# A change to a kernel

A Trainium2 kernel in Tile for eight cores. Each change is traced through the code before it is run; then its result is given, and at the end why.

## The inputs

From the reference program:

~~~python
D_MODEL = 1024
BATCH = 1
SEQ = 128
DEPTH = 2
DEC_BATCH = 1
DEC_SEQ = 128
PAST_LEN = 128
GRID_W = 64
N_EVEN = (DEPTH + 1) // 2
N_ODD = DEPTH // 2
POOL_WINDOWS = (2, 4, 8, 16)
POOL_GROUPS = 4
POOL_GROUP_DIM = D_MODEL // 8
POOL_DIM = POOL_GROUPS * POOL_GROUP_DIM
HEAD_DIM = 64
N_Q_HEADS = (D_MODEL // 2) // HEAD_DIM
N_KV_HEADS = 2
Q_PER_KV = N_Q_HEADS // N_KV_HEADS
Q_DIM = N_Q_HEADS * HEAD_DIM
KV_DIM = N_KV_HEADS * HEAD_DIM
ATTN_WINDOW = 128
ATTN_BLOCK = 128
ATTN_SCALE = HEAD_DIM ** -0.5
ROPE_BASE = 10000.0
ROPE_AXIS_DIM = HEAD_DIM // 2
IN_AB = POOL_DIM + Q_DIM + 2 * KV_DIM
MIX_AB = POOL_DIM + Q_DIM
CONV_DIM = D_MODEL
CONV_WIDTH = 31
N_GROUPS = 4
EXPERTS_PER_GROUP = 4
N_EXPERTS = N_GROUPS * EXPERTS_PER_GROUP
TOP_K_IN_GROUP = 2
EXPERT_HIDDEN = D_MODEL // 2
EPS = 1e-6
NEG_BIG = -1e30
kernel_name = "hybrid_pool_swa_conformer_hmoe_dit_step"
~~~

The reference program's inputs, by name, type and shape, before any split over the cores:

~~~text
x_prompt: bfloat16 [1, 128, 1024]
x_sample: bfloat16 [1, 128, 1024]
cache_k: bfloat16 [1, 1, 128, 2, 64]
cache_v: bfloat16 [1, 1, 128, 2, 64]
c: bfloat16 [1, 1024]
c_ctx: bfloat16 [1024]
w_ada: bfloat16 [2, 1024, 6144]
b_ada: bfloat16 [2, 6144]
norm_mix_g: bfloat16 [2, 1024]
norm_ffn_g: bfloat16 [2, 1024]
w_in_ab: bfloat16 [1, 1024, 1280]
pool_w: bfloat16 [1, 4, 128, 128]
pool_scale: bfloat16 [1, 512]
attn_sink: bfloat16 [1, 8]
w_out_ab: bfloat16 [1, 1024, 1024]
conv_w1: bfloat16 [1, 1024, 2048]
conv_b1: bfloat16 [1, 2048]
conv_dw: bfloat16 [1, 31, 1024]
conv_dw_b: bfloat16 [1, 1024]
conv_ln_g: bfloat16 [1, 1024]
conv_ln_b: bfloat16 [1, 1024]
conv_w2: bfloat16 [1, 1024, 1024]
conv_b2: bfloat16 [1, 1024]
router_grp: bfloat16 [2, 1024, 4]
router_exp: bfloat16 [2, 4, 1024, 4]
moe_w1: bfloat16 [2, 16, 1024, 512]
moe_w3: bfloat16 [2, 16, 1024, 512]
moe_w2: bfloat16 [2, 16, 512, 1024]
final_g: bfloat16 [1024]
~~~

## The kernel

This version passes the check below.

~~~python
import numpy as np
import ml_dtypes
from concourse import mybir
import concourse.bass as bass
BF = mybir.dt.bfloat16
F32 = mybir.dt.float32
I32 = mybir.dt.int32
A = mybir.AluOpType
AF = mybir.ActivationFunctionType
AX = mybir.AxisListType
ALL = ("core_a", "core_b", "hbm")
EPS = 1e-6
C = 64
def input_shard_spec():
    return {
        "c": (None, ALL),
        "c_ctx": (ALL,),
        "w_ada": (None, ALL, None),
        "cache_k": (None, None, None, "core_a", None),
        "cache_v": (None, None, None, "core_a", None),
        "pool_w": (None, ("core_a", "core_b"), None, "hbm"),
        "pool_scale": (None, ALL),
        "attn_sink": (None, ALL),
        "conv_dw": (None, None, ALL),
        "conv_dw_b": (None, ALL),
        "moe_w1": (None, ALL, None, None),
        "moe_w3": (None, ALL, None, None),
        "moe_w2": (None, ALL, None, None),
    }
def _tables():
    n = np.arange(128)
    inv = 10000.0 ** (-np.arange(0, 32, 2, dtype=np.float32) / np.float32(32))
    def tab(p):
        ang = p[:, None].astype(np.float32) * inv[None, :].astype(np.float32)
        ang = np.concatenate([ang, ang], axis=-1)
        return np.cos(ang), np.sin(ang)
    cr, sr = tab(n // 64)
    cc, sc = tab(n % 64)
    cos = np.concatenate([cr, cc], axis=-1).T
    sin = np.concatenate([sr, sc], axis=-1).T
    f = np.zeros((128, 256), np.float32)
    f[:, 0:128] = np.concatenate([cos * 0.125, cos], 0)
    f[:, 128:256] = np.concatenate([sin * 0.125, sin], 0)
    b = np.zeros((128, 512), np.float32)
    b[:, 0:128] = np.eye(128)
    b[:, 128:256] = (n[:, None] < n[None, :]) - 1000.0 * np.eye(128)
    b[:, 256:512] = np.arange(256)[None, :]
    m = np.zeros((4, 128, 128), np.float32)
    for g, w in enumerate((2, 4, 8, 16)):
        lo = w // 2
        hi = w - lo - 1
        for t in range(128):
            s, e = max(t - lo, 0), min(t + hi + 1, 128)
            m[g, s:e, t] = 1.0 / (e - s)
            m[g, t, t] -= 1.0
    return f, b.astype(ml_dtypes.bfloat16), m.astype(ml_dtypes.bfloat16)
def kernel(tc, ins, outs):
    nc = tc.nc
    E = mybir.EngineType
    pid = nc.partition_id()
    with tc.sbuf_pool(name="sb", bufs=1) as sb, tc.psum_pool(name="pp", bufs=1) as pp:
        with tc.manual_schedule(engines={E.PE, E.DVE, E.Activation, E.SP}):
            _body(tc, ins, outs, pid, sb, pp)
def _body(tc, ins, outs, pid, sb, pp):
    nc = tc.nc
    G = [list(range(8))]
    V, S, P, D = nc.vector, nc.scalar, nc.tensor, nc.sync
    tf, tb, tm = _tables()
    tabf = nc.inline_tensor(tf, name="tabf")
    tabb = nc.inline_tensor(tb, name="tabb")
    tabm = nc.inline_tensor(tm, name="tabm")
    SYNC = mybir.DependencyInfo(mybir.DependencyClass.Sync, mybir.DependencyReason.DATA)
    def p1(dt=F32, cols=512):
        return pp.tile([128, cols], dt, name="p1", tag="p1", bufs=8)
    def T(shape, dt, name, tag=None, bufs=1):
        return sb.tile(shape, dt, name=name, tag=tag or name, bufs=bufs)
    def B4(shape, name):
        return sb.tile(shape, BF, name=name, tag="b4", bufs=3)
    stream = []
    gates, held = {}, []
    def big(out, in_, lag=4, gate=None):
        i = D.dma_start(out=out, in_=in_)
        if len(stream) >= lag:
            tc.add_manual_dep(i.ins, stream[-lag].ins.name, SYNC, reason="throttle")
        if gate:
            held.append((i, gate))
        stream.append(i)
    block = {}
    def open_block(outs_, n):
        block["ctx"] = tc.collective(replica_groups=G, shared_outs=outs_, sems=n)
        block["cc"] = block["ctx"].__enter__()
        block["k"] = 0
    def close_block():
        block["ctx"].__exit__(None, None, None)
    def exchange(out, in_, pat, sizes=None, form="repeat", wait=True):
        cc = block["cc"]
        sem = cc.sems[block["k"]]
        block["k"] += 1
        inc = cc.remote_dma_broadcast_einops(out, in_, remote_sem=sem, sizes=sizes, **{form: pat})
        if not wait:
            return lambda: cc.wait_inc(sem, inc, acquire=[out])
        cc.wait_inc(sem, inc, acquire=[out])
    def RB(shape, name, tag, dt=BF):
        return sb.tile(shape, dt, name=name, tag=tag, bufs=1)
    LN_SET, SILU_SET = "natural_log_exp_and_others", "silu_and_others"
    S.preload_act_table_set("exp_and_others")
    cs_raw = T([128, 2], BF, "cs_raw")
    D.dma_start(out=cs_raw[:, 0:1], in_=ins["c_ctx"][:].unsqueeze(1))
    S.dma_start(out=cs_raw[:, 1:2], in_=ins["c"][:].rearrange("o p -> p o"))
    wada = [T([128, 6144], BF, "wada0", tag="wada")]
    xtok = B4([128, 2, 1024], "xtok")
    big(wada[0][:, 0:1024], ins["w_ada"][0, :, 0:1024], 99)
    big(wada[0][:, 1024:2048], ins["w_ada"][0, :, 1024:2048], 99)
    big(xtok[:, 0], ins["x_prompt"][0], 99)
    big(xtok[:, 1], ins["x_sample"][0], 99)
    cb = T([128, 512], BF, "cb")
    D.dma_start(out=cb[:], in_=tabb[:])
    identb, umat = cb[:, 0:128], cb[:, 128:256]
    bada = T([128, 2, 6, 8], BF, "bada")
    D.dma_start(out=bada[:, 0], in_=ins["b_ada"][0].rearrange("(c p j) -> p c j", c=6, j=8))
    gvec = T([128, 6, 8], BF, "gvec")
    D.dma_start(out=gvec[:, 0:2], in_=ins["norm_mix_g"].rearrange("l (p j) -> p l j", j=8))
    wz = T([128, 8, 320], BF, "wz", tag="wz")
    wkv = T([128, 8, 256], BF, "wkv")
    w_in = ins["w_in_ab"][0].rearrange("(p k) f -> p k f", k=8)
    ckt = T([128, 64], BF, "ckt")
    cvt = T([128, 64], BF, "cvt")
    wpool = T([128, 64], BF, "wpool")
    mg = T([128, 128], BF, "mg")
    scraw = T([128, 1], BF, "scraw")
    sinkb = T([1, 1], BF, "sinkb")
    xown = T([32, 1024], BF, "xown", tag="t2", bufs=3)
    rraw = T([128, 2, 5, 32], BF, "rraw")
    cf = T([128, 256], F32, "cf")
    cosT, sinT = cf[:, 0:128], cf[:, 128:256]
    V.memset(scraw[:], 1.0)
    big(wkv[:, 0:4], w_in[:, 0:4, 1024:1280], 99, gate="m0a")
    big(wkv[:, 4:8], w_in[:, 4:8, 1024:1280], 99)
    big(wz[:, :, 0:64], w_in[:, :, bass.ds(pid * 64 + 512, 64)], 99)
    big(wz[:, 0:4, 192:320], w_in[:, 0:4, bass.ds((pid // 2) * 128, 128)])
    big(wz[:, 4:8, 192:320], w_in[:, 4:8, bass.ds((pid // 2) * 128, 128)])
    D.dma_start(out=ckt[:], in_=ins["cache_k"][0, 0, :, 0, :])
    big(wada[0][:, 2048:3072], ins["w_ada"][0, :, 2048:3072])
    D.dma_start(out=cf[:], in_=tabf[:])
    D.dma_start(out=sinkb[:], in_=ins["attn_sink"][:])
    big(wada[0][:, 3072:4096], ins["w_ada"][0, :, 3072:4096])
    D.dma_start(out=mg[:], in_=tabm[bass.ds(pid // 2, 1), :, :].rearrange("o p f -> (o p) f"))
    big(wada[0][:, 4096:5120], ins["w_ada"][0, :, 4096:5120])
    D.dma_start(out=cvt[:], in_=ins["cache_v"][0, 0, :, 0, :])
    big(wada[0][:, 5120:6144], ins["w_ada"][0, :, 5120:6144])
    D.dma_start(out=wpool[:], in_=ins["pool_w"][0, 0])
    wo = T([128, 1024], BF, "wo")
    big(wo[0:64], ins["w_out_ab"][0, bass.ds(pid * 64, 64), :])
    D.dma_start(out=scraw[0:64, :], in_=ins["pool_scale"][0].unsqueeze(1))
    big(wo[64:128], ins["w_out_ab"][0, bass.ds(pid * 64 + 512, 64), :])
    vrow = T([50, 128], BF, "vrow")
    small = [
        lambda: D.dma_start(out=xown[0:16, :], in_=ins["x_prompt"][0, bass.ds(pid * 16, 16), :]),
        lambda: D.dma_start(out=xown[16:32, :], in_=ins["x_sample"][0, bass.ds(pid * 16, 16), :]),
        lambda: D.dma_start(out=gvec[:, 2:4], in_=ins["norm_ffn_g"].rearrange("l (p j) -> p l j", j=8)),
        lambda: D.dma_start(out=rraw[:, 0, 0], in_=ins["router_grp"][0].rearrange("(p k) e -> p (k e)", k=8)),
        lambda: D.dma_start(out=rraw[:, 0, 1:5], in_=ins["router_exp"][0].rearrange("g (p k) e -> p g (k e)", k=8)),
        lambda: D.dma_start(out=vrow[16:47, :], in_=ins["conv_dw"][0]),
        lambda: D.dma_start(out=vrow[0:8, :], in_=ins["conv_ln_g"][0].rearrange("(k p) -> k p", p=128)),
        lambda: D.dma_start(out=vrow[8:16, :], in_=ins["conv_ln_b"][0].rearrange("(k p) -> k p", p=128)),
        lambda: D.dma_start(out=vrow[47:48, :], in_=ins["conv_dw_b"][:]),
        lambda: D.dma_start(out=vrow[48:50, :], in_=ins["conv_b1"][0].rearrange("(h c) -> h c", h=2)[:, bass.ds(pid * 128, 128)]),
        lambda: D.dma_start(out=bada[:, 1], in_=ins["b_ada"][1].rearrange("(c p j) -> p c j", c=6, j=8)),
    ]
    w1t, w3t, w2t = {}, {}, {}
    def load_moe(l, gate):
        w1t[l] = T([128, 2, 8, 512], BF, f"moe_w1_{l}")
        w3t[l] = T([128, 2, 8, 512], BF, f"moe_w3_{l}")
        for e in range(2):
            for nm, t in (("moe_w1", w1t[l]), ("moe_w3", w3t[l])):
                for q in range(4):
                    big(t[:, e, 2 * q:2 * q + 2], ins[nm][l, e].rearrange("(p k) f -> p k f", k=8)[:, 2 * q:2 * q + 2],
                        gate=gate.get(e * 8 + (nm == "moe_w3") * 4 + q))
                    if small:
                        small.pop(0)()
    def load_w2(l, gate):
        w2t[l] = T([128, 2, 4, 1024], BF, f"moe_w2_{l}", tag="moe_w2")
        for q in range(4):
            for e in range(2):
                big(w2t[l][:, e, q], ins["moe_w2"][l, e].rearrange("(k p) n -> p k n", p=128)[:, q], gate=gate if q + e == 0 else None)
    load_moe(0, {7: "m0b"})
    wada.append(T([128, 6144], BF, "wada1", tag="wada"))
    def load_wada1(a, b):
        for q in range(a, b):
            big(wada[1][:, q * 1024:(q + 1) * 1024], ins["w_ada"][1, :, q * 1024:(q + 1) * 1024])
    load_wada1(0, 2)
    load_w2(0, "h2_0")
    load_wada1(2, 6)
    wc1 = T([128, 8, 2, 128], BF, "wc1", tag="wz")
    for h in range(2):
        big(wc1[:, :, h], ins["conv_w1"][0].rearrange("(p k) f -> p k f", k=8)[:, :, bass.ds(pid * 128 + 1024 * h, 128)])
    D.dma_start(out=gvec[:, 5], in_=ins["conv_b2"][0].rearrange("(p j) -> p j", j=8))
    D.dma_start(out=rraw[:, 1, 0], in_=ins["router_grp"][1].rearrange("(p k) e -> p (k e)", k=8))
    D.dma_start(out=rraw[:, 1, 1:5], in_=ins["router_exp"][1].rearrange("g (p k) e -> p g (k e)", k=8))
    wc2 = T([128, 8, 1024], BF, "wc2")
    for q in range(8):
        big(wc2[:, q], ins["conv_w2"][0, q * 128:(q + 1) * 128, :], gate="yr1" if q == 2 else None)
    D.dma_start(out=gvec[:, 4], in_=ins["final_g"][:].rearrange("(p j) -> p j", j=8))
    def warm(n):
        pw = p1()
        for _ in range(n):
            P.matmul(pw[:], lhsT=onesw[:, 0:128], rhs=onesw[:], start=True, stop=True)
    ones_mean = T([128, 128], BF, "ones_mean")
    V.memset(ones_mean[:], 1.0 / 1024)
    onesw = T([128, 512], BF, "onesw")
    V.memset(onesw[:], 1.0)
    ones_b = onesw[:, 0:128]
    warm(6)
    epst = T([128, 1], F32, "epst")
    V.memset(epst[:], EPS)
    def bc16(ap):
        return ap.rearrange("p j s -> p (j s)").unsqueeze(2).broadcast_to([128, ap.shape[1] * 2, 16])
    def v3(ap):
        return ap.rearrange("p j (s t) -> p (j s) t", s=2)
    def bcj(ap, n=8):
        return ap.unsqueeze(1).broadcast_to([128, n, 32])
    def rs_lnexp(out, in_, parts, scale=1.0):
        S.activation(out, in_, AF.Ln, bias=epst[0:parts, 0:1], scale=scale)
        S.activation(out, out, AF.Exp, scale=-0.5)
    th_c = T([128, 2], F32, "th_c")
    S.activation(th_c[:], cs_raw[:], AF.Tanh, scale=0.5)
    S.preload_act_table_set(LN_SET)
    csf = T([128, 2], F32, "csf")
    V.scalar_tensor_tensor(out=csf[:], in0=th_c[:], scalar=1.0, in1=cs_raw[:], op0=A.add, op1=A.mult)
    cs = T([128, 2], BF, "cs")
    V.tensor_scalar(out=cs[:], in0=csf[:], scalar1=0.5, scalar2=None, op0=A.mult)
    mods = T([128, 2, 6, 8, 2], F32, "mods")
    class Mod:
        def __init__(self, l, c0, c1, nm):
            self.l, self.c0, self.c1, self.nm, self.n = l, c0, c1, nm, (c1 - c0) * 16
            self.allp = RB([128, 9, self.n], nm + "_all", "mall" + nm[-1], F32)
            self.out = self.allp[:, 0:8]
        def bias(self):
            V.tensor_copy(self.allp[:, 8].rearrange("p (c s) -> p c s", s=2),
                          bada[:, self.l, self.c0:self.c1].rearrange("p c j -> p (c j)").unsqueeze(2).broadcast_to([128, self.n // 2, 2]))
        def mm(self):
            l, c0, n = self.l, self.c0, self.n
            self.pm = p1()
            wv = wada[l][:].rearrange("k (c p j) -> k c j p", c=6, j=8)
            for ci in range(c0, self.c1):
                for j in range(8):
                    i = (ci - c0) * 8 + j
                    P.matmul(self.pm[:, 2 * i:2 * i + 2], lhsT=wv[:, ci, j, :], rhs=cs[:], start=True, stop=True)
            part = T([128, n], F32, self.nm + "_part")
            gates[self.nm] = V.tensor_copy(part[:], self.pm[:, 0:n])
            exchange(self.out, part[:], "R p f -> S p R f")
        def red(self):
            V.tensor_reduce(out=mods[:, self.l, self.c0:self.c1].rearrange("p c j s -> p (c j s)"),
                            in_=self.allp[:].rearrange("p r f -> p f r"), axis=AX.X, op=A.add)
    def scale_of(l, chunk, gi, nm):
        t = T([128, 8, 2], F32, nm)
        V.scalar_tensor_tensor(out=t[:], in0=mods[:, l, chunk], scalar=1.0,
                               in1=gvec[:, gi].unsqueeze(2).broadcast_to([128, 8, 2]), op0=A.add, op1=A.mult)
        return t
    m0a, m0g, m0b = Mod(0, 0, 2, "m0a"), Mod(0, 2, 3, "m0g"), Mod(0, 3, 6, "m0b")
    yr0 = RB([128, 8, 256], "yr0", "ra")
    htok0 = RB([128, 2, 1024], "htok0", "rb")
    gat0 = RB([128, 2, 18], "gat0", "gat", F32)
    open_block([m0a.out, m0g.out, yr0[:], m0b.out, htok0[:], gat0[:]], 6)
    m0a.mm()
    m0a.bias()
    warm(5)
    ssq = T([128, 2], F32, "ssq")
    junk = B4([128, 2, 1024], "junk")
    rst0 = T([128, 2], F32, "rst0")
    xn = B4([128, 2, 1024], "xn")
    S.activation(junk[:, 0], xtok[:, 0], AF.Square, accum_out=ssq[:, 0:1])
    V.scalar_tensor_tensor(out=junk[:, 1], in0=xtok[:, 1], scalar=1.0, in1=xtok[:, 1], op0=A.mult, op1=A.mult, accum_out=ssq[:, 1:2])
    pst = []
    for s in range(2):
        rs_lnexp(rst0[:, s:s + 1], ssq[:, s:s + 1], 128, 1.0 / 1024)
        V.tensor_scalar(out=xn[:, s], in0=xtok[:, s], scalar1=rst0[:, s:s + 1], scalar2=None, op0=A.mult)
        pst.append([p1(BF, 512), p1(BF, 512)])
        xv = xn[:, s].rearrange("t (p j) -> t j p", j=8)
        for j in range(8):
            P.transpose(pst[s][j // 4][:, (j % 4) * 128:(j % 4 + 1) * 128], xv[:, j, :], identb)
    S.copy(wz[:, :, 64:192].rearrange("p k (x d) -> p k x d", x=2),
           wkv[:].rearrange("p k (x h d) -> p k x h d", x=2, h=2)[:, :, :, bass.ds(pid // 4, 1), :].rearrange("p k x o d -> p k x (o d)"))
    wrot = T([128, 8, 128], BF, "wrot", tag="t2", bufs=3)
    zv = wz[:, :, 0:128].rearrange("p k (b h d) -> p k b h d", h=2, d=16)
    rv = wrot[:].rearrange("p k (b h d) -> p k b h d", h=2, d=16)
    warm(2)
    m0a.red()
    A1 = scale_of(0, 1, 0, "A1")
    hT = B4([128, 2, 8, 128], "hT")
    psqk, psva = [p1(), None], [p1(), None]
    for s in range(2):
        for jj, j in enumerate((0, 4, 1, 5, 2, 6, 3, 7)):
            o, i = hT[:, s, j], pst[s][j // 4][:, (j % 4) * 128:(j % 4 + 1) * 128]
            if j >= 4:
                S.activation(o, i, AF.Identity, scale=A1[:, j, s:s + 1], bias=mods[:, 0, 0, j, s:s + 1])
            else:
                V.tensor_scalar(out=o, in0=i, scalar1=A1[:, j, s:s + 1], scalar2=mods[:, 0, 0, j, s:s + 1], op0=A.mult, op1=A.add)
            if s == 1 and jj == 0:
                V.tensor_scalar(out=rv[:, :, :, 0, :], in0=zv[:, :, :, 1, :], scalar1=-1.0, scalar2=None, op0=A.mult)
                V.tensor_copy(rv[:, :, :, 1, :], zv[:, :, :, 0, :])
                psqk[1], psva[1], psrot = p1(), p1(), p1()
            f, l = jj == 0, jj == 7
            P.matmul(psqk[s][:, 0:128], lhsT=wz[:, j, 0:128], rhs=o, start=f, stop=l)
            if s == 1:
                P.matmul(psrot[:, 0:128], lhsT=wrot[:, j, :], rhs=o, start=f, stop=l)
            P.matmul(psva[s][:, 0:192], lhsT=o, rhs=wz[:, j, 128:320], start=f, stop=l)
    psc = p1(BF, 1024)
    P.transpose(psc[0:64, 0:128], ckt[:], identb)
    kcT = T([64, 128], BF, "kcT")
    S.copy(kcT[:], psc[0:64, 0:128])
    ones1 = T([1, 128], F32, "ones1")
    V.memset(ones1[:], 1.0)
    sink1 = T([1, 1], F32, "sink1")
    S.copy(sink1[:], sinkb[:])
    qT = T([64, 2, 128], BF, "qT")
    kT = T([64, 2, 128], BF, "kT")
    r1 = T([128, 128], F32, "r1")
    r2 = T([128, 128], F32, "r2")
    atok = T([128, 2, 128], BF, "atok")
    vtok = T([128, 2, 64], BF, "vtok")
    S.mul(qT[:, 0], psqk[0][0:64, 0:128], 0.125)
    S.copy(kT[:, 0], psqk[0][64:128, 0:128])
    S.copy(atok[:, 0], psva[0][:, 64:192])
    S.copy(vtok[:, 0], psva[0][:, 0:64])
    V.tensor_tensor(out=r1[:], in0=psqk[1][:, 0:128], in1=cosT, op=A.mult)
    V.tensor_tensor(out=r2[:], in0=psrot[:, 0:128], in1=sinT, op=A.mult)
    V.tensor_tensor(out=qT[:, 1], in0=r1[0:64, :], in1=r2[0:64, :], op=A.add)
    V.tensor_tensor(out=kT[:, 1], in0=r1[64:128, :], in1=r2[64:128, :], op=A.add)
    pss = [p1(), p1()]
    P.matmul(pss[0][:, 128:129], lhsT=ones1[:], rhs=sink1[:], start=True, stop=True)
    P.matmul(pss[1][:, 256:257], lhsT=ones1[:], rhs=sink1[:], start=True, stop=True)
    P.matmul(pss[0][:, 0:128], lhsT=qT[:, 0], rhs=kT[:, 0], start=True, stop=True)
    P.matmul(pss[1][:, 128:256], lhsT=qT[:, 1], rhs=kcT[:], start=True, stop=True)
    P.matmul(pss[1][:, 0:128], lhsT=qT[:, 1], rhs=kT[:, 1], start=True, stop=True)
    nm = T([128, 2], F32, "nm")
    pr = T([128, 386], F32, "pr", tag="t2", bufs=3)
    den = T([128, 2], F32, "den")
    rden = T([128, 2], F32, "rden")
    prn = T([128, 384], BF, "prn")
    V.reduce_max(out=nm[:, 0:1], in_=pss[0][:, 0:129], axis=AX.X, negate=True)
    S.activation(pr[:, 0:129], pss[0][:, 0:129], AF.Exp, bias=nm[:, 0:1], accum_out=den[:, 0:1])
    V.reduce_max(out=nm[:, 1:2], in_=pss[1][:, 0:257], axis=AX.X, negate=True)
    S.activation(pr[:, 129:386], pss[1][:, 0:257], AF.Exp, bias=nm[:, 1:2], accum_out=den[:, 1:2])
    S.copy(atok[:, 1], psva[1][:, 64:192])
    S.copy(vtok[:, 1], psva[1][:, 0:64])
    m0g.mm()
    m0g.bias()
    V.reciprocal(rden[:, 0:1], den[:, 0:1])
    V.tensor_scalar(out=prn[:, 0:128], in0=pr[:, 0:128], scalar1=rden[:, 0:1], scalar2=None, op0=A.mult)
    V.reciprocal(rden[:, 1:2], den[:, 1:2])
    V.tensor_scalar(out=prn[:, 128:384], in0=pr[:, 129:385], scalar1=rden[:, 1:2], scalar2=None, op0=A.mult)
    psp = p1()
    poolT = T([128, 256], BF, "poolT")
    pspt = [p1(BF, 1024), p1(BF, 1024)]
    pT = T([128, 384], BF, "pT")
    psy = [p1(), p1()]
    P.matmul(psp[:, 0:128], lhsT=atok[:, 0, :], rhs=mg[:], start=True, stop=True)
    P.matmul(psp[:, 128:256], lhsT=atok[:, 1, :], rhs=mg[:], start=True, stop=True)
    P.transpose(pspt[0][:, 0:128], prn[:, 0:128], identb)
    S.copy(pT[:, 0:128], pspt[0][:, 0:128])
    S.copy(poolT[:], psp[:, 0:256])
    P.transpose(pspt[1][:, 0:128], prn[:, 128:256], identb)
    P.transpose(pspt[1][:, 128:256], prn[:, 256:384], identb)
    V.tensor_copy(pT[:, 128:384], pspt[1][:, 0:256])
    P.matmul(psy[0][64:128, 0:128], lhsT=vtok[:, 0, :], rhs=pT[:, 0:128], start=True, stop=True)
    P.matmul(psy[0][0:64, 0:128], lhsT=wpool[:], rhs=poolT[:, 0:128], start=True, stop=True)
    P.matmul(psy[1][0:64, 0:128], lhsT=wpool[:], rhs=poolT[:, 128:256], start=True, stop=True)
    P.matmul(psy[1][64:128, 0:128], lhsT=vtok[:, 1, :], rhs=pT[:, 128:256], start=True, stop=False)
    P.matmul(psy[1][64:128, 0:128], lhsT=cvt[:], rhs=pT[:, 256:384], start=False, stop=True)
    scol = T([128, 1], F32, "scol")
    V.tensor_copy(scol[:], scraw[:])
    ysrc = T([128, 8, 32], BF, "ysrc")
    V.tensor_scalar(out=ysrc[:, :, 0:16], in0=psy[0][:, 0:128].rearrange("p (r t) -> p r t", t=16), scalar1=scol[:, 0:1], scalar2=None, op0=A.mult)
    S.mul(ysrc[:, :, 16:32], psy[1][:, 0:128].rearrange("p (r t) -> p r t", t=16), scol[:, 0:1])
    def exchange_sum(yr, ysb):
        exchange(yr[:], ysb[:].rearrange("p r j t -> p r (j t)"), "R p S f -> S p R f", form="rearrange")
    def psum_sum(yr):
        ps = p1()
        for r in range(8):
            P.matmul(ps[:, 0:256], lhsT=identb, rhs=yr[:, r, :], start=(r == 0), stop=(r == 7))
        return ps[:, 0:256].rearrange("p (j t) -> p j t", j=8)
    def combine(ysb, lhs, rhs):
        for q in range(4):
            for h in range(2):
                ps = p1()
                for j in range(2):
                    P.matmul(ps[:, j * 128:(j + 1) * 128], lhsT=lhs(q * 2 + j), rhs=rhs(q, h), start=True, stop=True)
                src = ps[:, 0:256].rearrange("p (j r t) -> p j r t", j=2, r=4)
                dst = ysb[:, 4 * h:4 * h + 4, q * 2:q * 2 + 2, :].rearrange("p r j t -> p j r t")
                i = (V.tensor_copy if h == 0 else S.copy)(dst, src)
        return i
    ysb0 = B4([128, 8, 8, 32], "ysb0")
    wov = wo[:].rearrange("p (n j) -> p j n", j=8)
    combine(ysb0, lambda j: wov[:, j, :], lambda q, h: ysrc[:, 4 * h:4 * h + 4, :].rearrange("p r t -> p (r t)"))
    exchange_sum(yr0, ysb0)
    m0g.red()
    m0b.mm()
    m0b.bias()
    psx = p1(BF, 1024)
    xov = xown[:].rearrange("t (p j) -> t j p", j=8)
    for j in range(8):
        P.transpose(psx[:, j * 32:(j + 1) * 32], xov[:, j, :], identb[0:32, 0:32])
    x0 = T([128, 8, 32], F32, "x0", tag="xres", bufs=3)
    S.copy(x0[:].rearrange("p j t -> p (j t)"), psx[:, 0:256])
    pskv = p1()
    for j in range(8):
        P.matmul(pskv[:, 0:256], lhsT=hT[:, 0, j], rhs=wkv[:, j, :], start=(j == 0), stop=(j == 7))
    kvo = T([128, 256], BF, "kvo")
    S.copy(kvo[:], pskv[:, 0:256])
    S.dma_start(out=outs[2][0, 0].rearrange("n h d -> n (h d)"), in_=kvo[:, 0:128])
    S.dma_start(out=outs[3][0, 0].rearrange("n h d -> n (h d)"), in_=kvo[:, 128:256])
    wrf = T([128, 2, 8, 20], F32, "wrf")
    def router_w(l):
        V.tensor_copy(wrf[:, l, :, 0:4], rraw[:, l, 0].rearrange("p (k e) -> p k e", k=8))
        V.tensor_copy(wrf[:, l, :, 4:20].rearrange("p k (g e) -> p g k e", g=4), rraw[:, l, 1:5].rearrange("p g (k e) -> p g k e", k=8))
    cB, AmL, bbL = {}, {}, {}
    def router_bias(l):
        AmL[l] = scale_of(l, 4, 2 + l, f"Am{l}")
        bbL[l] = T([128, 8, 32], F32, "bb")
        V.tensor_copy(v3(bbL[l][:]), bc16(mods[:, l, 3]))
    def router_bias_mm(l):
        pb = p1()
        for j in range(8):
            P.matmul(pb[0:32, 0:20], lhsT=bbL[l][:, j, :], rhs=wrf[:, l, j, :], start=(j == 0), stop=(j == 7))
        cB[l] = T([32, 20], F32, f"cB{l}")
        V.tensor_copy(cB[l][:], pb[0:32, 0:20])
    router_w(0)
    sum4 = T([128, 32], BF, "sum4")
    sum4f = T([128, 32], F32, "sum4f")
    V.tensor_reduce(out=sum4f[:], in_=identb.rearrange("p (g t) -> p t g", g=4), axis=AX.X, op=A.add)
    V.tensor_copy(sum4[:], sum4f[:])
    iotam = T([128, 256], F32, "iotam", tag="cf")
    V.tensor_scalar(out=iotam[:], in0=cb[:, 256:512], scalar1=-1000.0, scalar2=None, op0=A.add)
    def residual(x, ps, gate, nm):
        t = T([128, 8, 32], F32, nm + "_t", tag="res_t")
        y = T([128, 8, 32], F32, nm, tag="xres", bufs=3)
        V.tensor_tensor(out=v3(t[:]), in0=v3(ps), in1=bc16(gate), op=A.mult)
        V.tensor_tensor(out=y[:], in0=t[:], in1=x, op=A.add)
        return y
    def square(x):
        sq = T([128, 8, 32], BF, "sq", tag="sq")
        S.activation(sq[:], x, AF.Square)
        return sq
    def rstd_bc(sq):
        ps = p1()
        for j in range(8):
            P.matmul(ps[:, 0:32], lhsT=ones_mean[:], rhs=sq[:, j, :], start=(j == 0), stop=(j == 7))
        return ps[:, 0:32]
    def rstd_tok(sq):
        ps = p1()
        for j in range(8):
            P.matmul(ps[0:32, 0:1], lhsT=sq[:, j, :], rhs=ones_mean[:, 0:1], start=(j == 0), stop=(j == 7))
        return ps[0:32, 0:1]
    m0b.red()
    router_bias(0)
    warm(2)
    x1 = residual(x0[:], psum_sum(yr0), mods[:, 0, 2], "x1")
    def moe(l, x, xname, htok, gat, fill_ag, next_block, fill_disp, fill_e0, fill_a0, fill_e1, fill_ex):
        n_ = "f"
        Bm = mods[:, l, 3]
        sq = square(x[:])
        xa = T([128, 8, 32], F32, n_ + "xa", tag="tmp1k", bufs=3)
        V.tensor_tensor(out=v3(xa[:]), in0=v3(x[:]), in1=bc16(AmL[l][:]), op=A.mult)
        pv, pb = rstd_tok(sq), rstd_bc(sq)
        pr_ = p1()
        for j in range(8):
            P.matmul(pr_[0:32, 0:20], lhsT=xa[:, j, :], rhs=wrf[:, l, j, :], start=(j == 0), stop=(j == 7))
        router_bias_mm(l)
        rt = T([32, 1], F32, n_ + "rt")
        rb = T([128, 32], F32, n_ + "rb")
        S.activation(rt[:], pv, AF.Ln, bias=epst[0:32, 0:1])
        S.activation(rb[:], pb, AF.Ln, bias=epst[:, 0:1])
        S.activation(rt[:], rt[:], AF.Exp, scale=-0.5)
        S.activation(rb[:], rb[:], AF.Exp, scale=-0.5)
        h = T([128, 8, 32], BF, n_ + "h", tag="hh")
        hx = T([128, 8, 32], F32, n_ + "hx", tag="tmp1k", bufs=3)
        pt = [p1(BF, 512), p1(BF, 512)]
        def hpart(q, step):
            sl = slice(4 * q, 4 * q + 4)
            if step == 0:
                V.tensor_tensor(out=hx[:, sl], in0=xa[:, sl], in1=bcj(rb[:], 4), op=A.mult)
            else:
                V.tensor_tensor(out=v3(h[:, sl]), in0=v3(hx[:, sl]), in1=bc16(Bm[:, sl]), op=A.add)
                for j in range(4 * q, 4 * q + 4):
                    P.transpose(pt[q][0:32, (j - 4 * q) * 128:(j - 4 * q + 1) * 128], h[:, j, :], identb)
        lg = T([32, 20], F32, n_ + "lg")
        V.scalar_tensor_tensor(out=lg[:], in0=pr_[0:32, 0:20], scalar=rt[:, 0:1], in1=cB[l][:], op0=A.mult, op1=A.add)
        hpart(0, 0)
        gm = T([32, 2], F32, n_ + "gm")
        V.reduce_max(out=gm[:, 0:1], in_=lg[:, 0:4], axis=AX.X)
        V.reduce_max(out=gm[:, 1:2], in_=lg[:, 0:4], axis=AX.X, negate=True)
        hpart(0, 1)
        pay = T([32, 18], F32, n_ + "pay")
        ge = T([32, 4], F32, n_ + "ge")
        S.activation(ge[:], lg[:, 0:4], AF.Exp, bias=gm[:, 1:2], accum_out=pay[:, 17:18])
        pen = T([32, 4], F32, n_ + "pen")
        V.tensor_scalar(out=pen[:], in0=lg[:, 0:4], scalar1=gm[:, 0:1], scalar2=1.0, op0=A.is_equal, op1=A.subtract)
        hpart(1, 0)
        em = T([32, 16], F32, n_ + "em")
        V.scalar_tensor_tensor(out=em[:].rearrange("p (g e) -> p g e", g=4), in0=pen[:].unsqueeze(2).broadcast_to([32, 4, 4]), scalar=1e30,
                               in1=lg[:, 4:20].rearrange("p (g e) -> p g e", g=4), op0=A.mult, op1=A.add)
        hpart(1, 1)
        nv = T([32, 1], F32, n_ + "nv")
        V.reduce_max(out=nv[:], in_=em[:], axis=AX.X, negate=True)
        t8 = T([32, 8], F32, n_ + "t8")
        V.max(out=t8[:], in_=em[:])
        ee = T([32, 16], F32, n_ + "ee")
        S.activation(ee[:], em[:], AF.Exp, bias=nv[:, 0:1])
        hsrc = T([32, 1024], BF, n_ + "hsrc", tag="t2", bufs=3)
        S.copy(hsrc[:, 0:512], pt[0][0:32, :])
        V.scalar_tensor_tensor(out=pay[:, 0:16], in0=em[:], scalar=t8[:, 1:2], in1=ee[:], op0=A.is_ge, op1=A.mult, accum_out=pay[:, 16:17])
        gates[f"h2_{l}"] = V.tensor_copy(hsrc[:, 512:1024], pt[1][0:32, :])
        S.preload_act_table_set(SILU_SET)
        pat = "R (s t) f -> S (R t) s f"
        exchange(gat[:], pay[:], pat, sizes=dict(s=2, t=16))
        exchange(htok[:], hsrc[:], pat, sizes=dict(s=2, t=16))
        yr = next_block()
        fill_ag()
        mk = T([128, 2, 2], BF, n_ + "mk")
        V.tensor_scalar(out=mk[:], in0=gat[:, :, bass.ds(pid * 2, 2)], scalar1=0.0, scalar2=None, op0=A.is_gt)
        psn = p1()
        P.matmul(psn[:, 0:2], lhsT=umat, rhs=mk[:, 0], start=True, stop=True)
        P.matmul(psn[:, 2:4], lhsT=umat, rhs=mk[:, 1], start=True, stop=False)
        P.matmul(psn[:, 2:4], lhsT=ones_b, rhs=mk[:, 0], start=False, stop=True)
        P.matmul(psn[:, 4:6], lhsT=ones_b, rhs=mk[:, 0], start=True, stop=False)
        P.matmul(psn[:, 4:6], lhsT=ones_b, rhs=mk[:, 1], start=False, stop=True)
        pos = T([128, 6], F32, n_ + "pos")
        V.tensor_copy(pos[:], psn[:, 0:6])
        sel0 = T([128, 4, C], BF, n_ + "sel")
        V.tensor_tensor(out=sel0[:], in0=iotam[:, 0:C].unsqueeze(1).broadcast_to([128, 4, C]),
                        in1=pos[:, 0:4].unsqueeze(2).broadcast_to([128, 4, C]), op=A.is_equal)
        g2 = T([128, 2, 2], F32, n_ + "g2")
        gd = T([128, 2], F32, n_ + "gd")
        V.tensor_tensor(out=gd[:], in0=gat[:, :, 16], in1=gat[:, :, 17], op=A.mult)
        V.reciprocal(gd[:], gd[:])
        V.tensor_tensor(out=g2[:], in0=gat[:, :, bass.ds(pid * 2, 2)], in1=gd[:].unsqueeze(2).broadcast_to([128, 2, 2]), op=A.mult)
        ysb = B4([128, 8, 8, 32], "ysb")
        ph = [p1() for _ in range(4)]
        hs = T([128, 8, 2 * C], BF, n_ + "hs", tag="t2", bufs=3)
        sv = sel0[:].rearrange("p (s e) c -> p s (e c)", s=2)
        for q in range(4):
            for j in range(2):
                jj = 2 * q + j
                for s in range(2):
                    P.matmul(ph[q][:, j * 128:(j + 1) * 128], lhsT=htok[:, s, jj * 128:(jj + 1) * 128], rhs=sv[:, s], start=(s == 0), stop=(s == 1))
            (V.tensor_copy if q % 2 == 0 else S.copy)(hs[:, 2 * q:2 * q + 2].rearrange("p j c -> p (j c)"), ph[q][:, 0:256])
        fill_disp()
        ov = T([1, 4], F32, n_ + "ov")
        unit_t = T([1, 16], I32, n_ + "unit")
        V.tensor_scalar(out=unit_t[:, 13:15], in0=pos[0:1, 4:6], scalar1=float(C), scalar2=None, op0=A.is_gt)
        V.tensor_scalar(out=ov[:, 0:2], in0=pos[0:1, 4:6], scalar1=2.0 * C, scalar2=None, op0=A.is_gt)
        V.scalar_tensor_tensor(out=ov[:, 2:4], in0=pos[0:1, 4:6], scalar=3.0 * C, in1=ov[:, 0:2], op0=A.is_gt, op1=A.add)
        ue = T([1, 6], F32, n_ + "ue")
        uo = T([1, 6], F32, n_ + "uo")
        V.tensor_scalar(out=ue[:], in0=cb[0:1, 256:262], scalar1=ov[:, 2:3], scalar2=None, op0=A.is_ge)
        V.tensor_copy(unit_t[:, 0:6], ue[:])
        V.tensor_scalar(out=uo[:], in0=ue[:], scalar1=ov[:, 2:3], scalar2=-2.0, op0=A.mult, op1=A.add)
        V.tensor_tensor(out=uo[:], in0=cb[0:1, 256:262], in1=uo[:], op=A.subtract)
        V.tensor_scalar(out=unit_t[:, 6:12], in0=uo[:], scalar1=float(C), scalar2=None, op0=A.mult)
        V.tensor_tensor(out=unit_t[:, 12:13], in0=ov[:, 2:3], in1=ov[:, 3:4], op=A.add)
        om = T([1, 1], F32, n_ + "om")
        V.reduce_max(out=om[:], in_=pos[0:1, 4:6], axis=AX.X)
        V.tensor_scalar(out=unit_t[:, 15:16], in0=om[:], scalar1=float(C), scalar2=None, op0=A.is_gt)
        selg0 = T([128, 4, C], BF, n_ + "selg")
        V.tensor_tensor(out=selg0[:], in0=sel0[:], in1=g2[:].rearrange("p s e -> p (s e)").unsqueeze(2).broadcast_to([128, 4, C]), op=A.mult)
        aT = T([128, 2, 4, C], BF, n_ + "aT")
        phg, phu = [p1(), p1()], [p1(), p1()]
        for e in range(2):
            for ps, w in ((phg[e], w1t), (phu[e], w3t)):
                for ft in range(4):
                    for j in range(8):
                        P.matmul(ps[:, ft * C:(ft + 1) * C], lhsT=w[l][:, e, j, ft * 128:(ft + 1) * 128], rhs=hs[:, j, e * C:(e + 1) * C], start=(j == 0), stop=(j == 7))
            u = T([128, 4 * C], F32, n_ + "u", bufs=2)
            if e == 0:
                fill_a0()
                anyov = nc.values_load(unit_t[0:1, 15:16], min_val=0, max_val=1)
            S.activation(u[:], phg[e][:, 0:4 * C], AF.Silu)
            (fill_e0, fill_e1)[e]()
            V.tensor_tensor(out=aT[:, e].rearrange("p f c -> p (f c)"), in0=u[:], in1=phu[e][:, 0:4 * C], op=A.mult)
            if e == 0:
                pst_ = p1(BF, 1024)
                gv = selg0[:].rearrange("p (s e) c -> p s (e c)", s=2)
                for s in range(2):
                    P.transpose(pst_[:, s * 128:(s + 1) * 128], gv[:, s], identb)
                sgT = T([128, 8, 2, 16], BF, n_ + "sgT")
                S.copy(sgT[:].rearrange("p r s t -> p s r t"), pst_[:, 0:256].rearrange("p (s r t) -> p s r t", s=2, r=8))
        py = [p1() for _ in range(4)]
        yo = T([128, 1024], BF, n_ + "yo", tag="t2", bufs=3)
        w2v = w2t[l][:].rearrange("p e f (n j) -> p e f j n", j=8)
        for h_ in range(4):
            for ft in range(4):
                for e in range(2):
                    P.matmul(py[h_][e * C:(e + 1) * C, 0:256], lhsT=aT[:, e, ft, :], rhs=w2v[:, e, ft, 2 * h_:2 * h_ + 2, :], start=(ft == 0), stop=(ft == 3))
            (S.copy if h_ % 2 == 0 else V.tensor_copy)(yo[:, h_ * 256:(h_ + 1) * 256], py[h_][:, 0:256])
        def tok(t, h):
            return t[:, 4 * h:4 * h + 4].rearrange("p r s t -> p (r s t)")
        gates[f"yr{l + 1}"] = combine(ysb, lambda j: yo[:, j * 128:(j + 1) * 128], lambda q, h: tok(sgT, h))
        def flex(e, iv=None):
            if iv is None:
                es = slice(e, e + 1)
                io = iotam[:, C:2 * C]
                hi = C
            else:
                EN = mybir.EngineType
                es = bass.ds(nc.values_load(unit_t[0:1, bass.ds(iv, 1)], engines=[EN.PE, EN.DVE], min_val=0, max_val=1), 1)
                io = iotam[:, bass.ds(nc.values_load(unit_t[0:1, bass.ds(iv + 6, 1)], engines=[EN.DVE], min_val=C, max_val=3 * C), C)]
                hi = 0
            sel = T([128, 2, C], BF, n_ + "sel", tag=n_ + "sel")
            V.tensor_tensor(out=sel[:], in0=io.unsqueeze(1).broadcast_to([128, 2, C]),
                            in1=pos[:, 0:4].rearrange("p (s e) -> p s e", s=2)[:, :, es].broadcast_to([128, 2, C]), op=A.is_equal)
            phf = [p1(), p1()]
            hsf = T([128, 8, C], BF, n_ + "hsf", tag="t2", bufs=3)
            for q in range(2):
                for j in range(4 * q, 4 * q + 4):
                    for s in range(2):
                        P.matmul(phf[q][:, (j - 4 * q) * C:(j - 4 * q + 1) * C], lhsT=htok[:, s, j * 128:(j + 1) * 128], rhs=sel[:, s], start=(s == 0), stop=(s == 1))
                (V.tensor_copy if q == 0 else S.copy)(hsf[:, 4 * q:4 * q + 4].rearrange("p j c -> p (j c)"), phf[q][:, 0:4 * C])
            selg = T([128, 2, 2, C], BF, n_ + "selg", tag=n_ + "selg")
            for dup in range(2):
                V.tensor_tensor(out=selg[:, :, dup], in0=sel[:], in1=g2[:, :, es].broadcast_to([128, 2, C]), op=A.mult)
            pg, pu = p1(), p1()
            for j in range(8):
                P.matmul(pg[0:C, :], lhsT=hsf[:, j], rhs=w1t[l][:, es, j, :].rearrange("p o c -> p (o c)"), start=(j == 0), stop=(j == 7))
                P.matmul(pu[hi:hi + C, :], lhsT=hsf[:, j], rhs=w3t[l][:, es, j, :].rearrange("p o c -> p (o c)"), start=(j == 0), stop=(j == 7))
            pq = p1(BF, 1024)
            for s in range(2):
                P.transpose(pq[:, s * 128:(s + 1) * 128], selg[:, s].rearrange("p d c -> p (d c)"), identb)
            pc = {}
            for q in range(2):
                for h in range(2):
                    pc[q, h] = p1()
                    P.matmul(pc[q, h][:], lhsT=identb, rhs=ysb[:, 4 * h:4 * h + 4, 4 * q:4 * q + 4, :].rearrange("p r j t -> p j r t"), start=True, stop=False)
            sgf = T([128, 8, 2, 16], BF, n_ + "sgf")
            u = T([128, 8 * C], F32, n_ + "uf", tag="t2", bufs=3)
            at = T([C, 8 * C], BF, n_ + "at")
            for z in range(2):
                zs = slice(z * 4 * C, (z + 1) * 4 * C)
                S.activation(u[hi:hi + C, zs], pg[0:C, zs], AF.Silu)
                V.tensor_tensor(out=at[:, zs], in0=u[hi:hi + C, zs], in1=pu[hi:hi + C, zs], op=A.mult)
            S.copy(sgf[:].rearrange("p r s t -> p s r t"), pq[:, 0:256].rearrange("p (s r t) -> p s r t", s=2, r=8))
            pa = pq
            for ft in range(4):
                P.transpose(pa[:, 256 + ft * C:256 + (ft + 1) * C], at[:, ft * 128:(ft + 1) * 128], identb[0:C, 0:C])
            af = T([128, 4, C], BF, n_ + "af")
            V.tensor_copy(af[:].rearrange("p f c -> p (f c)"), pa[:, 256:256 + 4 * C])
            pyf = [pg, pu]
            yof = T([128, 1024], BF, n_ + "yof", tag="t2", bufs=3)
            for ft in range(4):
                for h_ in range(2):
                    wv = w2v[:, es, ft, 4 * h_:4 * h_ + 4, :].rearrange("p o j n -> p (o j) n")
                    P.matmul(pyf[h_][h_ * hi:h_ * hi + C, :], lhsT=af[:, ft, :], rhs=wv, start=(ft == 0), stop=(ft == 3))
            for h_ in range(2):
                r = slice(h_ * hi, h_ * hi + C)
                (S.copy if h_ == 0 else V.tensor_copy)(yof[r, h_ * 512:(h_ + 1) * 512], pyf[h_][r])
            for q in range(2):
                r = slice(q * hi, q * hi + C)
                for h in range(2):
                    for j in range(4):
                        jj = 4 * q + j
                        P.matmul(pc[q, h][:, j * 128:(j + 1) * 128], lhsT=yof[r, jj * 128:(jj + 1) * 128], rhs=tok(sgf[r], h), start=False, stop=(j == 3))
                    dst = ysb[:, 4 * h:4 * h + 4, q * 4:q * 4 + 4, :].rearrange("p r j t -> p j r t")
                    (V.tensor_copy if h == 0 else S.copy)(dst, pc[q, h][:].rearrange("p (j r t) -> p j r t", j=4, r=4))
        with tc.If(anyov > 0):
            for e in range(2):
                with tc.If(nc.values_load(unit_t[0:1, 13 + e:14 + e], min_val=0, max_val=1) > 0):
                    flex(e)
            nun = nc.values_load(unit_t[0:1, 12:13], min_val=0, max_val=4)
            with tc.If(nun > 0):
                with tc.For_i(0, nun, 1) as iv:
                    flex(None, iv)
        S.preload_act_table_set(LN_SET)
        exchange_sum(yr, ysb)
        fill_ex()
        return residual(x[:], psum_sum(yr), mods[:, l, 5], xname)
    diag = T([128, 31, 128], BF, "diag")
    upad = T([128, 2, 160], BF, "upad")
    vc = T([128, 50], F32, "vc")
    lng, lnb, dw, dwb, b1u = vc[:, 0:8], vc[:, 8:16], vc[:, 16:47], vc[:, 47:48], vc[:, 48:49]
    b1g = T([128, 1], F32, "b1g")
    dwh = T([128, 31], F32, "dwh")
    def conv_prep():
        router_w(1)
        psv = p1(BF, 1024)
        P.transpose(psv[:, 0:50], vrow[:], identb[0:50, 0:50])
        V.tensor_copy(vc[:], psv[:, 0:50])
        V.tensor_scalar(out=b1g[:], in0=vc[:, 49:50], scalar1=0.5, scalar2=None, op0=A.mult)
        V.tensor_scalar(out=dwh[:], in0=dw, scalar1=0.5, scalar2=None, op0=A.mult)
        V.memset(upad[:], 0.0)
    def mkdiag(a, b, act=False):
        for k in range(a, b):
            if act:
                S.mul(diag[:, k], identb, dwh[:, k:k + 1])
                continue
            V.tensor_scalar(out=diag[:, k], in0=identb, scalar1=dw[:, k:k + 1], scalar2=0.5, op0=A.mult, op1=A.mult)
    gb = T([128, 8, 2], F32, "gb")
    A3h = []
    def l1_mods():
        m1[0].mm()
        m1[0].bias()
        warm(4)
    def l1_prep():
        m1[0].red()
        A3h.append(scale_of(1, 1, 1, "A3"))
    def nop():
        pass
    def block2():
        close_block()
        m1.extend([Mod(1, 0, 2, "m1a"), Mod(1, 2, 6, "m1b")])
        ex.extend([RB([128, 8, 256], "yr1", "rc"), RB([128, 8, 256], "hall", "rd"), T([128, 8, 32], BF, "ua")])
        open_block([m1[0].out, ex[0][:], ex[1][:], m1[1].out, ex[2][:]], 5)
        return ex[0]
    m1, ex = [], []
    x2 = moe(0, x1, "x2", htok0, gat0, l1_mods, block2, conv_prep, lambda: mkdiag(0, 11), lambda: mkdiag(11, 17, True), lambda: (l1_prep(), mkdiag(17, 22)), nop)
    sq = square(x2[:])
    xa = T([128, 8, 32], F32, "cxa", tag="tmp1k", bufs=3)
    V.tensor_tensor(out=v3(xa[:]), in0=v3(x2[:]), in1=bc16(A3h[0][:]), op=A.mult)
    rb = T([128, 32], F32, "crb")
    rs_lnexp(rb[:], rstd_bc(sq), 128)
    S.preload_act_table_set(SILU_SET)
    h3 = T([128, 8, 32], BF, "h3", tag="hh")
    V.tensor_tensor(out=xa[:], in0=xa[:], in1=bcj(rb[:]), op=A.mult)
    gates["h3"] = V.tensor_tensor(out=v3(h3[:]), in0=v3(xa[:]), in1=bc16(mods[:, 1, 0]), op=A.add)
    load_moe(1, {0: "h3", 9: "usrc"})
    load_w2(1, None)
    m1b, hall, ua = m1[1], ex[1], ex[2]
    exchange(hall[:], h3[:].rearrange("p j t -> p (j t)"), "R p f -> S p R f")
    m1b.mm()
    m1b.bias()
    warm(3)
    mkdiag(22, 31)
    hv = hall[:].rearrange("p r (j t) -> p r j t", j=8)
    psu, psg = p1(), p1()
    for j in range(8):
        P.matmul(psg[:, 0:256], lhsT=wc1[:, j, 1, :], rhs=hv[:, :, j, :], start=(j == 0), stop=(j == 7))
    for j in range(8):
        P.matmul(psu[:, 0:256], lhsT=wc1[:, j, 0, :], rhs=hv[:, :, j, :], start=(j == 0), stop=(j == 7))
    thg = T([128, 256], F32, "thg", tag="tmp1k", bufs=3)
    S.activation(thg[:], psg[:, 0:256], AF.Tanh, scale=0.5, bias=b1g[:, 0:1])
    S.preload_act_table_set(LN_SET)
    V.tensor_scalar(out=thg[:], in0=thg[:], scalar1=1.0, scalar2=None, op0=A.add)
    for s in range(2):
        i1 = thg[:].rearrange("p (r s t) -> p s r t", r=8, s=2)[:, s]
        i0 = psu[:, 0:256].rearrange("p (r s t) -> p s r t", r=8, s=2)[:, s]
        V.scalar_tensor_tensor(out=upad[:, s, 15:143].rearrange("p (r t) -> p r t", r=8), in0=i0, scalar=b1u, in1=i1, op0=A.add, op1=A.mult)
    psd = p1()
    for k in range(31):
        P.matmul(psd[:, 0:256], lhsT=diag[:, k], rhs=upad[:, :, k:k + 128], start=(k == 0), stop=(k == 30))
    usrc = T([128, 8, 32], BF, "usrc")
    for s in range(2):
        o = usrc[:, :, s * 16:(s + 1) * 16]
        i = psd[:, s * 128:(s + 1) * 128].rearrange("p (r t) -> p r t", t=16)
        if s == 0:
            gates["usrc"] = V.tensor_scalar(out=o, in0=i, scalar1=dwb, scalar2=None, op0=A.add)
        else:
            S.activation(o, i, AF.Identity, bias=dwb)
    exchange(ua[:], usrc[:], "R p S f -> S p R f", form="rearrange")
    close_block()
    htok1 = RB([128, 2, 1024], "htok1", "ra")
    gat1 = RB([128, 2, 18], "gat1", "gat", F32)
    yr2 = RB([128, 8, 256], "yr2", "rb")
    fall = RB([128, 2, 1024], "fall", "rc")
    open_block([htok1[:], gat1[:], yr2[:], fall[:]], 5)
    m1b.red()
    router_bias(1)
    V.tensor_tensor(out=gb[:], in0=mods[:, 1, 2], in1=gvec[:, 5].unsqueeze(2).broadcast_to([128, 8, 2]), op=A.mult)
    x2b = T([128, 8, 32], F32, "x2b", tag="xres", bufs=3)
    V.tensor_tensor(out=v3(x2b[:]), in0=v3(x2[:]), in1=bc16(gb[:]), op=A.add)
    psm = p1()
    for r in range(8):
        P.matmul(psm[:, 0:32], lhsT=ones_mean[:], rhs=ua[:, r, :], start=(r == 0), stop=(r == 7))
    d = T([128, 8, 32], F32, "d", tag="tmp1k", bufs=3)
    V.tensor_tensor(out=d[:], in0=ua[:], in1=bcj(psm[:, 0:32]), op=A.subtract)
    sq = square(d[:])
    V.tensor_tensor(out=d[:], in0=d[:], in1=lng.unsqueeze(2).broadcast_to([128, 8, 32]), op=A.mult)
    rl = T([128, 32], F32, "rl")
    rs_lnexp(rl[:], rstd_bc(sq), 128)
    S.preload_act_table_set(SILU_SET)
    vs = T([128, 8, 32], BF, "vs")
    for q in range(2):
        sl = slice(4 * q, 4 * q + 4)
        V.tensor_tensor(out=d[:, sl], in0=d[:, sl], in1=bcj(rl[:], 4), op=A.mult)
        V.tensor_tensor(out=d[:, sl], in0=d[:, sl], in1=lnb[:, sl].unsqueeze(2).broadcast_to([128, 4, 32]), op=A.add)
        S.activation(vs[:, sl], d[:, sl], AF.Silu)
    S.preload_act_table_set(LN_SET)
    pw4 = [p1(), p1()]
    w4 = T([128, 1024], BF, "w4", tag="t2", bufs=3)
    wcv = wc2[:].rearrange("p r (n j) -> p r j n", j=8)
    for h in range(2):
        for a in range(2):
            for g in range(4):
                P.matmul(pw4[h][32 * g:32 * g + 32, :], lhsT=vs[:, g + 4 * a, :], rhs=wcv[:, g + 4 * a, 4 * h:4 * h + 4, :], start=(a == 0), stop=(a == 1), tile_position=(0, 32 * g))
        (V.tensor_copy if h == 0 else S.copy)(w4[:, h * 512:(h + 1) * 512], pw4[h][:])
    psw = p1()
    for j in range(8):
        P.matmul(psw[:, j * 32:(j + 1) * 32], lhsT=w4[:, j * 128:(j + 1) * 128], rhs=sum4[:], start=True, stop=True)
    x3 = residual(x2b[:], psw[:, 0:256].rearrange("p (j t) -> p j t", j=8), mods[:, 1, 2], "x3")
    x4 = moe(1, x3, "x4", htok1, gat1, lambda: warm(7), lambda: yr2, nop, nop, nop, nop, nop)
    sq = square(x4[:])
    yf = T([128, 8, 32], BF, "yf", tag="tmp1k", bufs=3)
    V.tensor_tensor(out=yf[:], in0=x4[:], in1=gvec[:, 4].unsqueeze(2).broadcast_to([128, 8, 32]), op=A.mult)
    pv = rstd_tok(sq)
    pf = [p1(BF, 512), p1(BF, 512)]
    for j in range(8):
        P.transpose(pf[j // 4][0:32, (j % 4) * 128:(j % 4 + 1) * 128], yf[:, j, :], identb)
    rf = T([32, 1], F32, "rf")
    rs_lnexp(rf[:], pv, 32)
    fsrc = T([32, 128, 8], BF, "fsrc", tag="t2", bufs=3)
    for a in range(2):
        for h in range(2):
            q = h if a == 0 else 1 - h
            o = fsrc[:, 64 * h:64 * h + 64, 4 * q:4 * q + 4].rearrange("t p j -> t j p")
            i = pf[q][0:32, :].rearrange("t (j p) -> t j p", j=4)[:, :, 64 * h:64 * h + 64]
            if h == 0:
                V.tensor_scalar(out=o, in0=i, scalar1=rf[:, 0:1], scalar2=None, op0=A.mult)
            else:
                S.mul(o, i, rf[:, 0:1])
    fw = [exchange(fall[:, a], fsrc[16 * a:16 * a + 16].rearrange("t p j -> t (p j)"), "R t f -> S (R t) f", wait=False) for a in range(2)]
    fw[0]()
    nc.sync.dma_start(out=outs[0][0], in_=fall[:, 0])
    fw[1]()
    nc.scalar.dma_start(out=outs[1][0], in_=fall[:, 1])
    close_block()
    for i, g in held:
        tc.add_manual_dep(i.ins, gates[g].ins.name, SYNC, reason="hold")
~~~

## The check

Each version is built for the chip and then run in the instruction-level simulator with its race detector on. The run must end, and the outputs must be finite and agree with the reference within bounds. A version can fail by a data race, a semaphore race, a deadlock, NaN or inf, wrong values, a read of memory that it has not written, or a refusal by the build. The simulator fills memory that was never written with NaN and refuses most reads of bytes that still belong to an earlier tile. Tile gives a tile its slot at its first write; tiles of one tag take their slots in the order in which the code first writes them, while other ready work may be reordered; a deadlock over slots is found when the kernel is built.

## Change 1, to the kernel above

~~~diff
--- before.py
+++ after.py
@@ -166,6 +166,9 @@
         lambda: D.dma_start(out=vrow[47:48, :], in_=ins["conv_dw_b"][:]),
         lambda: D.dma_start(out=vrow[48:50, :], in_=ins["conv_b1"][0].rearrange("(h c) -> h c", h=2)[:, bass.ds(pid * 128, 128)]),
         lambda: D.dma_start(out=bada[:, 1], in_=ins["b_ada"][1].rearrange("(c p j) -> p c j", c=6, j=8)),
+        lambda: D.dma_start(out=gvec[:, 5], in_=ins["conv_b2"][0].rearrange("(p j) -> p j", j=8)),
+        lambda: D.dma_start(out=rraw[:, 1, 0], in_=ins["router_grp"][1].rearrange("(p k) e -> p (k e)", k=8)),
+        lambda: D.dma_start(out=rraw[:, 1, 1:5], in_=ins["router_exp"][1].rearrange("g (p k) e -> p g (k e)", k=8)),
     ]
     w1t, w3t, w2t = {}, {}, {}
     def load_moe(l, gate):
@@ -178,25 +181,23 @@
                         gate=gate.get(e * 8 + (nm == "moe_w3") * 4 + q))
                     if small:
                         small.pop(0)()
+                    if l == 0 and (e, nm, q) == (1, "moe_w1", 3):
+                        load_wada1(0, 2)
     def load_w2(l, gate):
         w2t[l] = T([128, 2, 4, 1024], BF, f"moe_w2_{l}", tag="moe_w2")
         for q in range(4):
             for e in range(2):
                 big(w2t[l][:, e, q], ins["moe_w2"][l, e].rearrange("(k p) n -> p k n", p=128)[:, q], gate=gate if q + e == 0 else None)
-    load_moe(0, {7: "m0b"})
-    wada.append(T([128, 6144], BF, "wada1", tag="wada"))
     def load_wada1(a, b):
         for q in range(a, b):
             big(wada[1][:, q * 1024:(q + 1) * 1024], ins["w_ada"][1, :, q * 1024:(q + 1) * 1024])
-    load_wada1(0, 2)
+    wada.append(T([128, 6144], BF, "wada1", tag="wada"))
+    load_moe(0, {7: "m0b"})
     load_w2(0, "h2_0")
     load_wada1(2, 6)
     wc1 = T([128, 8, 2, 128], BF, "wc1", tag="wz")
     for h in range(2):
         big(wc1[:, :, h], ins["conv_w1"][0].rearrange("(p k) f -> p k f", k=8)[:, :, bass.ds(pid * 128 + 1024 * h, 128)])
-    D.dma_start(out=gvec[:, 5], in_=ins["conv_b2"][0].rearrange("(p j) -> p j", j=8))
-    D.dma_start(out=rraw[:, 1, 0], in_=ins["router_grp"][1].rearrange("(p k) e -> p (k e)", k=8))
-    D.dma_start(out=rraw[:, 1, 1:5], in_=ins["router_exp"][1].rearrange("g (p k) e -> p g (k e)", k=8))
     wc2 = T([128, 8, 1024], BF, "wc2")
     for q in range(8):
         big(wc2[:, q], ins["conv_w2"][0, q * 128:(q + 1) * 128, :], gate="yr1" if q == 2 else None)
@@ -680,7 +681,6 @@
     b1g = T([128, 1], F32, "b1g")
     dwh = T([128, 31], F32, "dwh")
     def conv_prep():
-        router_w(1)
         psv = p1(BF, 1024)
         P.transpose(psv[:, 0:50], vrow[:], identb[0:50, 0:50])
         V.tensor_copy(vc[:], psv[:, 0:50])
@@ -711,7 +711,7 @@
         open_block([m1[0].out, ex[0][:], ex[1][:], m1[1].out, ex[2][:]], 5)
         return ex[0]
     m1, ex = [], []
-    x2 = moe(0, x1, "x2", htok0, gat0, l1_mods, block2, conv_prep, lambda: mkdiag(0, 11), lambda: mkdiag(11, 17, True), lambda: (l1_prep(), mkdiag(17, 22)), nop)
+    x2 = moe(0, x1, "x2", htok0, gat0, l1_mods, block2, conv_prep, lambda: mkdiag(0, 11), lambda: mkdiag(11, 17, True), lambda: (l1_prep(), mkdiag(17, 22), router_w(1)), nop)
     sq = square(x2[:])
     xa = T([128, 8, 32], F32, "cxa", tag="tmp1k", bufs=3)
     V.tensor_tensor(out=v3(xa[:]), in0=v3(x2[:]), in1=bc16(A3h[0][:]), op=A.mult)
~~~

### Trace

1. The hunks, in order.
 - `small` gains three DMAs: `gvec[:, 5]`, `rraw[:, 1, 0]`, `rraw[:, 1, 1:5]`, so it has 14 entries instead of 11.
 - `load_moe` calls `load_wada1(0, 2)` at `(e, nm, q) == (1, "moe_w1", 3)` for `l == 0`; this touches tag `wada` (one slot) and `stream`.
 - `load_wada1` and `wada.append` now stand before `load_moe(0, ...)`; the separate `load_wada1(0, 2)` call goes.
 - The three late DMAs after `wc1` go.
 - `router_w(1)` leaves `conv_prep`, and joins the `fill_e1` lambda of the first `moe`; it touches `rraw[:, 1]` and `wrf[:, 1]`.

2. Names. Does `load_moe` find `load_wada1`? Its body runs at `load_moe(0, {7: "m0b"})`, below `def load_wada1` and below `wada.append(...)`. `wada[1]` exists by then. The variables `nm` and `q` are the loop's own. `load_moe(1, ...)` fails the test `l == 0`, so nothing is loaded twice.

3. The SP order of the first load, by hand. There are 2 x 2 x 4 = 16 `big` calls.
 - Trip 0: `w1` piece, then `xown[0:16]`.
 - Trip 7 (e=0, `moe_w3`, q=3): gated on "m0b", then `lnb` rows of `vrow`.
 - Trip 10: pops `bada[:, 1]`.
 - Trip 11 (e=1, `moe_w1`, q=3): pops `gvec[:, 5]`, then two `wada1` DMAs.
 - Trips 12 and 13: `moe_w3` pieces, then the two `rraw[:, 1]` DMAs.
 - Trips 14 and 15: `small` is empty.
 All 14 entries leave within the 16 trips, so none is lost or carried into the second load.

4. Slot of `wada`. With one slot, the first write of `wada1` needs every reader of `wada0` finished; the last is `m0b.mm()`. Can SP now stall ahead of something that `m0b.mm()` needs? Trip 7 already waits for `gates["m0b"]`, the `V.tensor_copy(part[:], self.pm[:, 0:n])` that follows those very matmuls. Trip 11 stands behind trip 7 on SP, which is in the manual schedule, so the slot wait asks for nothing beyond what trip 7 has already demanded.

5. Is trip 7 itself reachable? Code before the m0b copy reads `wada0`, `wz`, `wkv`, `cf`, `mg`, `ckt`, `cvt`, `wpool`, `wo`, `scraw` and `bada[:, 0]`, all issued on SP before `load_moe`. `xown` leaves on trips 0 and 1. The first eleven `small` entries keep their positions, so nothing required moves behind the gate.

6. Throttle. `tc.add_manual_dep(i.ins, stream[-lag].ins.name, ...)` points four back. The first `wada1` DMA depends on trip 8, the second on trip 9; trip 12 depends on trip 10, and trip 14 on the first `wada1` piece. Every edge points backwards along SP, so no cycle arises.

7. Later readers of the moved weights. `l1_mods` runs `Mod(1, 0, 2)`, reading columns 0 to 2047 of `wada[1]`: exactly pieces 0 and 1. Pieces 2 to 5 remain after `load_w2(0, "h2_0")` and serve `m1b`. The `moe_w3` pieces for e=1, now behind `wada1`, are read by `phu[1]` after the dispatch. Nothing on the way to "m0b" reads them.

8. `router_w(1)`. Who writes `rraw[:, 1]` first? Trips 12 and 13, code lines ahead of the read and on SP ahead of the "h2_0" gate. The copies run on Vector at e=1, after `mkdiag(17, 22)` and before the multiply into `aT[:, 1]`. The read therefore follows its traced writers, and the wait on DMA completion comes from Tile. The Trainium skill's DMA page says only the full increment means that all data landed; Tile's wait is for that completion.

9. `wrf[:, 1]`. Its first readers are the `pr_` matmuls and `router_bias_mm(1)` in the second `moe`. The new write is outside `tc.If(anyov > 0)`, hence always executed, and precedes them. Reads of `wrf[:, 0]` in the first `moe` touch other bytes and stand earlier. Operands keep their shapes, SBUF placement and fp32 output, so Vector takes them as before.

10. `gvec[:, 5]` is read only in `gb`, after the second collective block; `gvec[:, 4]` keeps its late DMA. The columns do not overlap with `gvec[:, 2:4]`, so there is no write conflict. No tile grows.

11. Forecast: no fault emerges. The riskiest new access is the first write of `wada1` amid the expert loads, closed by trip 7's hold on "m0b", which already implies that `wada0` has been read. A pass is expected.

Verdict before the run: it passes the check (chance of passing: 92 in 100).

### Result

The version passed the check.

## Why change 1 passed

A near version read memory that it had not written, or went out of bounds:

~~~text
concourse.bass_interp.WorkerFailure: Worker process crashed during simulation: 1 (exit code 1), 2 (exit code 1), 3 (exit code 1), 4 (exit code 1), 5 (exit code 1), 6 (exit code 1), 7 (exit code 1), 8 (exit code 1)
Worker 1 raised RuntimeError: Attempt to read data for sbuf tensor wrf_553 (id: 75) accessed memory that's uninitialized
(The other workers' errors are in this exception's `raised`, and on stderr.)
~~~

From that version to this one:

~~~diff
--- before.py
+++ after.py
@@ -712,5 +712,5 @@
         return ex[0]
     m1, ex = [], []
-    x2 = moe(0, x1, "x2", htok0, gat0, l1_mods, block2, conv_prep, lambda: mkdiag(0, 11), lambda: mkdiag(11, 17, True), lambda: (l1_prep(), mkdiag(17, 22)), nop)
+    x2 = moe(0, x1, "x2", htok0, gat0, l1_mods, block2, conv_prep, lambda: mkdiag(0, 11), lambda: mkdiag(11, 17, True), lambda: (l1_prep(), mkdiag(17, 22), router_w(1)), nop)
     sq = square(x2[:])
     xa = T([128, 8, 32], F32, "cxa", tag="tmp1k", bufs=3)
~~~

The change takes `router_w(1)` out of `conv_prep`, and that call is the only writer of `wrf[:, 1]`. The weak point is therefore whether the copies happen anywhere else before layer 1 reads them. They do: the `fill_e1` lambda of the first `moe` now ends in `router_w(1)`, reached at `(fill_e0, fill_e1)[e]()` with `e == 1`. This is plain Python outside `tc.If(anyov > 0)`, so both copies are always emitted, and they precede the first readers, the `pr_` matmuls on `wrf[:, l, j, :]` with `l == 1` and `router_bias_mm(1)`.

The near version differs only in that lambda: the call is missing. Its message, a read of `wrf_553` that is "uninitialized", shows what the call prevents. `router_w(0)` writes only `wrf[:, 0]`, so the other half stays unwritten. The first read to trip is likely a `pr_` matmul of the second `moe`; the message names the tensor, not the instruction.

The source of the copies is written in time too: `rraw[:, 1, 0]` and `rraw[:, 1, 1:5]` are popped on trips 12 and 13 of `load_moe(0, ...)`. The early `load_wada1(0, 2)` stands behind trip 7, whose gate "m0b" follows the last read of `wada[0]`. The deciding rule, that most reads, this one of `wrf` among them, need an earlier write of those bytes, comes from the check and its message.

On a chip. No chip run of this version is shown, and a pass in the simulator leaves that open.

The trace in hindsight. The forecast was right. Step 9 decided it: the write of `wrf[:, 1]` is unconditional and stands before the `pr_` matmuls and `router_bias_mm(1)`. Step 8 supplied the order of its source, with trips 12 and 13 recounted as correct, and step 4 closed the `wada` slot through trip 7. The edges in step 6, four back (trips 8, 9, 10 and the first `wada1` piece), recount correctly. The closing ranked the `wada1` write as riskiest, while the near run points to `wrf[:, 1]`, which step 9 had already closed. The pass settles for the simulator the doubts about a slot deadlock and about late `rraw` data.

To carry over. When a call that fills part of a tile is moved between callbacks, check that it is still emitted once, unconditionally, before the first read of that part, and that its own source is loaded earlier; a sibling call may fill only the other half.
